# A change to a kernel

A Trainium2 kernel in raw Bass. Each change is traced through the code before it is run; then its result is given, and at the end why.

## The reference

~~~python
import math
import jax, jax.numpy as jnp
from jax import lax
import numpy as np
D_MODEL = 1024
BATCH = 1
SEQ = 512
DEPTH = 1
CHUNK = 64
MIX_WIDTH = D_MODEL
HG_WIDTH = MIX_WIDTH // 2
CONV_WIDTH = MIX_WIDTH - HG_WIDTH
HG_EXPAND = 128
HG_HEADS = HG_WIDTH // HG_EXPAND
HG_DK = HG_EXPAND
HG_DV = HG_WIDTH // HG_HEADS
CONV_K = 3
N_MEM = 256
XA_HEADS = 4
XA_HEAD_DIM = D_MODEL // XA_HEADS
D_FF = ((8 * D_MODEL // 3 + 255) // 256) * 256
IN_COLS = 4 * HG_WIDTH + 3 * CONV_WIDTH
EPS = 1e-6
kernel_name = "hymba_hgrn2_shortconv_macaron_block"
def rmsnorm(x, g):
    xf = x.astype(jnp.float32)
    y = xf * lax.rsqrt(jnp.mean(xf * xf, axis=-1, keepdims=True) + EPS)
    return (y * g.astype(jnp.float32)).astype(x.dtype)
def swiglu(h, w_gu, w_down):
    gate, up = jnp.split(h @ w_gu, 2, axis=-1)
    return (jax.nn.silu(gate) * up) @ w_down
def hgrn2_chunkwise(q, log_f, k, v):
    B, T, H, DK = q.shape
    DV = v.shape[-1]
    n = T // CHUNK
    def to_chunks(a):
        return a.astype(jnp.float32).reshape(B, n, CHUNK, H, a.shape[-1]).transpose(1, 0, 3, 2, 4)
    qc, lfc, kc, vc = to_chunks(q), to_chunks(log_f), to_chunks(k), to_chunks(v)
    causal = jnp.tril(jnp.ones((CHUNK, CHUNK), dtype=bool))
    def step(S, inp):
        qb, lfb, kb, vb = inp
        b = jnp.cumsum(lfb, axis=2)
        diff = b[:, :, :, None, :] - b[:, :, None, :, :]
        decay = jnp.exp(jnp.where(causal[None, None, :, :, None], diff, -jnp.inf))
        attn = jnp.einsum('bhtk,bhtsk,bhsk->bhts', qb, decay, kb)
        o = attn @ vb + jnp.einsum('bhtk,bhkv->bhtv', qb * jnp.exp(b), S)
        b_last = b[:, :, -1:, :]
        S_new = jnp.exp(b_last[:, :, 0, :])[..., None] * S + jnp.einsum(
            'bhsk,bhsv->bhkv', kb * jnp.exp(b_last - b), vb)
        return S_new, o
    S0 = jnp.zeros((B, H, DK, DV), jnp.float32)
    _, o = lax.scan(step, S0, (qc, lfc, kc, vc))
    return o.transpose(1, 0, 3, 2, 4).reshape(B, T, H, DV)
def causal_dwconv(u, w):
    C = u.shape[-1]
    return lax.conv_general_dilated(
        u, w.astype(u.dtype)[:, None, :], window_strides=(1,), padding=[(CONV_K - 1, 0)],
        dimension_numbers=('NWC', 'WIO', 'NWC'), feature_group_count=C)
def token_mixing(h, w_in, lb, hg_norm, conv_w, conv_norm, w_out):
    B, T, _ = h.shape
    p = h @ w_in
    q, fz, i, g, gb, gc, u = jnp.split(
        p, np.cumsum([HG_WIDTH] * 4 + [CONV_WIDTH] * 2).tolist(), axis=-1)
    lbf = lb.astype(jnp.float32)
    f = lbf + (1.0 - lbf) * jax.nn.sigmoid(fz.astype(jnp.float32))
    log_f = jnp.log(f)
    k = 1.0 - f
    shp = (B, T, HG_HEADS, HG_DK)
    o_hg = hgrn2_chunkwise(jax.nn.silu(q).reshape(shp), log_f.reshape(shp),
                           k.reshape(shp), i.reshape(B, T, HG_HEADS, HG_DV))
    o_hg = rmsnorm(o_hg.astype(h.dtype), hg_norm).reshape(B, T, HG_WIDTH) * jax.nn.silu(g)
    o_cv = rmsnorm(gb * causal_dwconv(gc * u, conv_w), conv_norm)
    return jnp.concatenate([o_hg, o_cv], axis=-1) @ w_out
def cross_attention(h, m, wq, wkv, wo):
    B, T, _ = h.shape
    M = m.shape[1]
    q = (h @ wq).reshape(B, T, XA_HEADS, XA_HEAD_DIM)
    k, v = jnp.split(m @ wkv, 2, axis=-1)
    k = k.reshape(B, M, XA_HEADS, XA_HEAD_DIM)
    v = v.reshape(B, M, XA_HEADS, XA_HEAD_DIM)
    s = jnp.einsum('bthd,bmhd->bhtm', q, k).astype(jnp.float32) * (1.0 / math.sqrt(XA_HEAD_DIM))
    pr = jax.nn.softmax(s, axis=-1).astype(v.dtype)
    o = jnp.einsum('bhtm,bmhd->bthd', pr, v).reshape(B, T, D_MODEL)
    return o @ wo
def setup_inputs(seed: int = 0) -> dict:
    key = jax.random.key(seed)
    ks = iter(jax.random.split(key, 32))
    def nrm(shape, scale):
        return jax.random.normal(next(ks), shape, jnp.float32) * scale
    def gain(shape):
        return 1.0 + nrm(shape, 0.02)
    L = DEPTH
    return {
        "x": nrm((BATCH, SEQ, D_MODEL), 1.0),
        "mem": nrm((BATCH, N_MEM, D_MODEL), 1.0),
        "ffn1_norm": gain((L, D_MODEL)),
        "ffn1_w_gu": nrm((L, D_MODEL, 2 * D_FF), D_MODEL ** -0.5),
        "ffn1_w_down": nrm((L, D_FF, D_MODEL), D_FF ** -0.5),
        "mix_norm": gain((L, D_MODEL)),
        "w_in": nrm((L, D_MODEL, IN_COLS), D_MODEL ** -0.5),
        "lb_logits": nrm((DEPTH + 1, HG_WIDTH), 0.5),
        "hg_norm": gain((L, HG_DV)),
        "conv_w": nrm((L, CONV_K, CONV_WIDTH), CONV_K ** -0.5),
        "conv_norm": gain((L, CONV_WIDTH)),
        "w_out": nrm((L, MIX_WIDTH, D_MODEL), MIX_WIDTH ** -0.5),
        "xa_norm": gain((L, D_MODEL)),
        "mem_norm": gain((L, D_MODEL)),
        "xa_wq": nrm((L, D_MODEL, D_MODEL), D_MODEL ** -0.5),
        "xa_wkv": nrm((L, D_MODEL, 2 * D_MODEL), D_MODEL ** -0.5),
        "xa_wo": nrm((L, D_MODEL, D_MODEL), D_MODEL ** -0.5),
        "ffn2_norm": gain((L, D_MODEL)),
        "ffn2_w_gu": nrm((L, D_MODEL, 2 * D_FF), D_MODEL ** -0.5),
        "ffn2_w_down": nrm((L, D_FF, D_MODEL), D_FF ** -0.5),
        "final_norm": gain((D_MODEL,)),
    }
def reference(x, mem, ffn1_norm, ffn1_w_gu, ffn1_w_down, mix_norm, w_in, lb_logits,
              hg_norm, conv_w, conv_norm, w_out, xa_norm, mem_norm, xa_wq, xa_wkv, xa_wo,
              ffn2_norm, ffn2_w_gu, ffn2_w_down, final_norm):
    lower_bounds = jnp.cumsum(jax.nn.softmax(lb_logits.astype(jnp.float32), axis=0), axis=0)
    for l in range(DEPTH):
        x = x + 0.5 * swiglu(rmsnorm(x, ffn1_norm[l]), ffn1_w_gu[l], ffn1_w_down[l])
        x = x + token_mixing(rmsnorm(x, mix_norm[l]), w_in[l], lower_bounds[l],
                             hg_norm[l], conv_w[l], conv_norm[l], w_out[l])
        x = x + cross_attention(rmsnorm(x, xa_norm[l]), rmsnorm(mem, mem_norm[l]),
                                xa_wq[l], xa_wkv[l], xa_wo[l])
        x = x + 0.5 * swiglu(rmsnorm(x, ffn2_norm[l]), ffn2_w_gu[l], ffn2_w_down[l])
    return rmsnorm(x, final_norm)
_drawn_inputs = setup_inputs
def setup_inputs(seed=0):
    import zlib
    import numpy as np
    out = dict(_drawn_inputs(seed))
    spreads = {}
    factors = {'ffn1_norm': 5.079,
     'lb_logits': 3.118,
     'hg_norm': 8.0,
     'conv_norm': 4.782,
     'xa_norm': 8.0,
     'mem_norm': 8.0,
     'ffn2_norm': 8.0,
     'final_norm': 2.952}
    for name, (base, spread) in spreads.items():
        noise = np.random.default_rng([zlib.crc32(name.encode()), seed]).standard_normal(out[name].shape)
        drawn = base * np.exp(spread * noise) if base else spread * noise
        out[name] = __import__('jax').numpy.asarray(drawn.astype(out[name].dtype))
    for name, factor in factors.items():
        out[name] = (out[name] * factor).astype(out[name].dtype)
    return out
~~~

## The kernel

This version passes the check below. Parts that the changes do not touch are left out, as marked.

~~~python
import concourse.bass as bass
from concourse import mybir
from contextlib import ExitStack
D = 1024
T = 512
KC = D // 128
FF = 2816
FC = FF // 128
HEADS = 4
CC = 4
M = 256
XH = 4
CHUNK = 128
NCH = T // CHUNK
TT = T // 128
EPS = 1e-6
HALVES = [slice(0, T // 2), slice(T // 2, T)]
SLOTS = 4
UNIT = 1024
# ... lines 20 to 26 stand in the diff
U_DOWN1 = U_FFN1 + N_UP
U_MIX = U_DOWN1 + N_DOWN
MIX_SLOTS = [("f", 0), ("q", 0), ("v", 0), ("v", 1), ("v", 2), ("v", 3),
# ... lines 30 to 52 left out
Q = T // 2
# ... lines 54 to 67 left out
def block_kernel(nc, w_all, x_t, mem_t, params, consts_mask, ident_d, out):
# ... lines 69 to 74 left out
    MULT, ADD, SUB = ALU.mult, ALU.add, ALU.subtract
    ctx = ExitStack()
    with ctx:
        def sb(name, shape, dt=f32, where=ctx):
            return where.enter_context(nc.sbuf_tensor(name, shape, dt))
        def sem(name):
            return ctx.enter_context(nc.semaphore(name))
# ... lines 82 to 87 left out
        rstd = sb("rstd", [128, T])
        acc = sb("acc", [128, T])
# ... lines 90 to 96 stand in the diff
        masks = sb("masks", [128, MASK_COLS], u8)
# ... lines 98 to 110 stand in the diff
            return ap.rearrange("p (k t) -> p k t", k=4)
        t_h = [by_k(tiles(zr, 2 * o, 2)) for o in range(4)]
# ... lines 113 to 121 left out
                return tiles(zr, j), tiles(zr, HID + j)
            return tiles(zr, NF + 2 * (j - NF)), tiles(zr, NF + 2 * (j - NF) + 1)
# ... lines 124 to 147 stand in the diff
        mh = sb("mh", [128, KC, M], f32r, kv_mem)
        ml = sb("ml", [128, KC, M], f32r, kv_mem)
# ... lines 150 to 165 left out
        score_bank = [ctx.enter_context(nc.psum_tensor(f"score{i}", [128, 512], f32)) for i in range(2)]
        o_bank = ctx.enter_context(nc.psum_tensor("o_bank", [128, 512], f32))
        n_bank = ctx.enter_context(nc.psum_tensor("n_bank", [128, 512], f32))
# ... lines 169 to 171 left out
        p1 = [rstd[:, 0:Q], rstd[:, Q:T]]
# ... lines 173 to 177 left out
        piece_hi = sem("piece_hi")
        piece_lo = sem("piece_lo")
# ... lines 180 to 185 stand in the diff
        x_gain = sem("x_gain")
        out_new = sem("out_new")
# ... lines 188 to 193 left out
        group_read = sem("group_read")
# ... lines 195 to 206 left out
        consts_ready = sem("consts_ready")
# ... lines 208 to 211 left out
        k_ready = sem("k_ready")
        act_out = sem("act_out")
        silu_done = sem("silu_done")
        lf_ready = sem("lf_ready")
        diff_ready = sem("diff_ready")
        exp_ready = sem("exp_ready")
        score_in = sem("score_in")
        score_done = sem("score_done")
        score_read = sem("score_read")
        kd_ready = sem("kd_ready")
        qd_ready = sem("qd_ready")
        kdT_ready = sem("kdT_ready")
        S_ready = sem("S_ready")
        o_done = sem("o_done")
# ... lines 226 to 273 left out
        DIFFS = len(LEVELS) + 1
        EXPS = DIFFS + 1
        FN = {s_: i for i, s_ in enumerate([s_ for s_ in MIX_SLOTS if s_[0] in "qfg"])}
# ... lines 277 to 281 left out
        for kind, i in MIX_SLOTS:
# ... lines 283 to 312 left out
        def x_slot(a):
            return 2 if a == 6 else a % 2
        def score_no(h, a):
            return NL * h + a
        block = ctx.enter_context(nc.Block())
        @block.sync
        def _(sp):
            sp.dma_start(par[:, :], params).then_inc(par_loaded, 16)
            for k in range(KC):
                sp.dma_start(x[:, k, :], x_t[k, :, :]).then_inc(x_loaded[k], 16)
                if k + 1 >= 2 and k + 1 < KC:
# ... lines 324 to 331 stand in the diff
                    for c in range(SLOTS):
                        sp.wait_ge(lo_ready, i * SLOTS + (c - SLOTS + 1))
                        sp.dma_start(raw[:, c, :], w_all[bass.ds(i * SLOTS + c, 1), :, :].rearrange("a p n -> p (a n)"))\
                          .then_inc(raw_loaded[c], 16)
            def pairs(u0, which):
                for j in range(ST[which]):
                    u, p = u0 + 2 * (PRE[which] + j), j % 2
                    if j < 2:
                        sp.wait_ge(lo_ready, u - 2)
                    else:
                        sp.wait_ge(sums_made, ST[0] * which + j - 1)
                        sp.wait_ge(a22_lo, ST[0] * which + j - 1)
                    sp.dma_start(raw[:, 2 * p + 1, :].rearrange("p (a n) -> p a n", a=2),
                                 w_all[u:u + 2, :, 0:T].rearrange("a p n -> p a n")).then_inc(raw_loaded[2 * p + 1], 16)
                    sp.dma_start(raw[:, 2 * p, :], w_all[u, :, :]).then_inc(raw_loaded[2 * p], 16)
                    sp.dma_start(a22[p], w_all[u + 1, :, T:2 * T]).then_inc(a22_loaded[p], 16)
                for c in range(SLOTS):
                    if c % 2 == 0:
                        sp.wait_ge(sums_made, ST[0] * which + ST[which] - 1 + c // 2)
                    sp.dma_start(raw[:, c, :], w_all[u0 + P_UNIT + c, :, :]).then_inc(raw_loaded[c], 16)
# ... lines 352 to 363 left out
        def _(pool):
            def lo(slot):
                for k in range(0, KC, 2):
                    two = slice(128 * k, 128 * k + 256)
                    ins = nc.gpsimd.tensor_tensor(wl[:, slot, two], raw[:, slot, two], wh[:, slot, two].bitcast(f32), SUB)
# ... lines 369 to 388 left out
        def _(act):
# ... lines 390 to 423 left out
            def link(ins):
                own[0] += 1
                ins.then_inc(act_step, 1)
                act.wait_ge(act_step, own[0])
# ... lines 428 to 588 left out
            for k in range(KC):
                ks = slice(128 * k, 128 * k + 128)
                if k > 0:
                    act.wait_ge(piece_loaded[k], 16)
                    ins = nc.scalar.activation(wh[:, :, ks], raw[:, :, ks], ACT.Copy)
                    if k < KC - 1:
                        ins.then_inc(piece_hi, 1)
                    else:
                        ins.then_inc(hi_ready, SLOTS)
                act.wait_ge(x_loaded[k], 16)
                nc.scalar.activation(xh[:, k, :], x[:, k, :], ACT.Copy, scale=pcol("ffn1", k)).then_inc(x_hi, 1)
# ... lines 600 to 602 left out
            act.wait_ge(consts_ready, 3)
            act.wait_ge(lb_diff, 1)
            nc.scalar.activation(lbs[:, 1:3, :], lbs[:, 1:3, :], ACT.Exp).then_inc(lb_exp, 1)
            ffn("ffn1", 0)
# ... lines 607 to 629 stand in the diff
                if kind == "N":
                    inverse_root(("N", h), osq[:, :], n_bank[:, :], 128)
                    act.wait_ge(cat_new, h + 1)
                    nc.scalar.activation(cat_h[:, h, :], onrm, ACT.Copy).then_inc(cat_hi, 1)
            for at, (kind, c) in enumerate(MIX_SLOTS):
                if at == 0:
                    inverse_root("mix", rstd[:, :], n_bank[:, :], D)
# ... lines 637 to 649 stand in the diff
                if at == len(MIX_SLOTS) - 2:
# ... lines 651 to 655 left out
            inverse_root("conv", osq[:, :], n_bank[:, :], 128 * CC)
# ... lines 657 to 678 left out
            for kind, i in XA_ORDER + [("T", 3), ("O", 3)]:
# ... lines 680 to 691 left out
                if kind == "S":
# ... lines 693 to 695 left out
                    for t in range(TT):
                        nc.scalar.activation(P[:, t, :], score_bank[t // 2][:, (t % 2) * M:(t % 2 + 1) * M], ACT.Exp,
                                             bias=smax[:, t:t + 1], scale=1.0 / 16, accum_out=ssum[:, t:t + 1])\
# ... lines 699 to 713 left out
            for h, bk in enumerate((n_bank, o_bank)):
# ... lines 715 to 718 left out
                nc.scalar.activation(rstd[:, HALVES[h]], rstd[:, HALVES[h]], ACT.Exp, scale=-0.5).then_inc(rms_ready, 1)
        @block.vector
        def _(dve):
            steps = [0]
            def link(ins):
                steps[0] += 1
                ins.then_inc(dve_step, 1)
                dve.wait_ge(dve_step, steps[0])
# ... lines 727 to 733 stand in the diff
            V_.memset(cols[:, :], 0.0).then_inc(c21_read, 2)
# ... lines 735 to 739 left out
            link(V_.tensor_tensor(lbs[:, 0, :], l0, l1, ALU.max))
            V_.tensor_tensor(lbs[:, 1, :], l0, lbs[:, 0, :], SUB)
            V_.tensor_tensor(lbs[:, 2, :], l1, lbs[:, 0, :], SUB).then_inc(lb_diff, 1)
# ... lines 743 to 775 left out
            def ffn(norm, which):
# ... lines 777 to 804 left out
                def t_make(o):
                    if o == 0:
                        dve.wait_ge(xn_new, KC * which + KC)
                        ins = V_.tensor_tensor(t_f[0], B11, B12, SUB)
                    elif o == 1:
                        dve.wait_ge(t_new, 4 * which + 1)
                        ins = V_.scalar_tensor_tensor(out=t_f[1], in0=t_f[0], scalar=-1.0, in1=B22, op0=MULT, op1=SUB)
                    elif o == 2:
                        ins = V_.tensor_tensor(t_f[2], B22, B12, SUB)
# ... lines 814 to 991 left out
            for k in range(KC):
# ... lines 993 to 999 left out
                ins = V_.tensor_tensor(wl[:, :, ks], raw[:, :, ks], wh[:, :, ks].bitcast(f32), SUB)
                if k < KC - 1:
                    ins.then_inc(piece_lo, 1)
                else:
                    ins.then_inc(lo_ready, SLOTS)
                dve.wait_ge(x_hi, k + 1)
                V_.scalar_tensor_tensor(out=xl[:, k, :], in0=x[:, k, :], scalar=pcol("ffn1", k),
                                        in1=xh[:, k, :].bitcast(f32), op0=MULT, op1=SUB).then_inc(x_lo, 1)
# ... lines 1008 to 1012 left out
            link(V_.tensor_tensor(lbs[:, 3, :], lbs[:, 1, :], lbs[:, 2, :], ADD))
# ... lines 1014 to 1069 stand in the diff
                if kind == "L":
                    if a == 0:
                        dve.wait_ge(k_ready, h + 1)
                        dve.wait_ge(silu_done, SN["q", h] + 1)
# ... lines 1074 to 1081 left out
                    factors(h, 2 * a)
                    factors(h, 2 * a + 1)
# ... lines 1084 to 1102 stand in the diff
                if kind == "S":
                    dve.wait_ge(n_done, N["S", h] + 1)
                    for c in range(NCH - 1):
                        u = n_bank[:, 128 * c:128 * c + 128]
                        if c == 0:
# ... lines 1108 to 1114 stand in the diff
                if kind == "N":
                    dve.wait_ge(rms_ready, R["N", h] + 1)
                    V_.tensor_tensor(onrm, o_bank[:, :], osq[:, :], MULT).then_inc(o_read, 1)
                    dve.wait_ge(o_read, h + 1)
                    dve.wait_ge(silu_done, SN["g", h] + 1)
                    V_.scalar_tensor_tensor(out=onrm, in0=onrm, scalar=pcol("hgn", 0),
                                            in1=gb[:, h % 2, :], op0=MULT, op1=MULT).then_inc(cat_new, 1)
                    dve.wait_ge(cat_hi, h + 1)
                    V_.tensor_tensor(cat_l[:, h, :], onrm, cat_h[:, h, :].bitcast(f32), SUB)\
                        .then_inc(cat_lo, 1)
            for at, (kind, c) in enumerate(MIX_SLOTS):
# ... lines 1126 to 1152 stand in the diff
                elif c == 3:
                    dve.wait_ge(unit_used, U_MIX + at + 1)
                    for t in range(TT):
                        V_.tensor_scalar(V[:, t, :], bank[(G_V + t) % 4][:, :], cols[:, t:t + 1], None, MULT)\
                            .then_inc(group_read, 1)
                for st in STEPS[at]:
# ... lines 1159 to 1173 stand in the diff
            dve.wait_ge(rms_ready, R["conv"] + 1)
            for c in range(CC + 1):
# ... lines 1176 to 1178 left out
                if c > 0:
                    dve.wait_ge(cat_hi, HEADS + c)
                    V_.tensor_tensor(cat_l[:, HEADS + c - 1, :], convO[:, c - 1, :],
                                     cat_h[:, HEADS + c - 1, :].bitcast(f32), SUB).then_inc(cat_lo, 1)
            clear()
            V_.memset(rstd[:, M:2 * M], 0.0).then_inc(msq_added, 1)
            for k in range(KC):
                dve.wait_ge(msq_ready, k + 1)
                dve.wait_ge(msq_added, k + 1)
                V_.tensor_tensor(rstd[:, M:2 * M], rstd[:, M:2 * M], msq[:, k % 2, :], ADD).then_inc(msq_added, 1)
            for m in range(KC):
# ... lines 1190 to 1192 left out
                for k in range(2 * (m - 2), 2 * (m - 1)) if 2 <= m < 6 else ():
                    V_.scalar_tensor_tensor(out=memf[:, k, :], in0=memf[:, k, :], scalar=pcol("mem", k),
                                            in1=rstd[:, 0:M], op0=MULT, op1=MULT).then_inc(mem_norm, 1)
# ... lines 1196 to 1204 left out
            for kind, i in XA_ORDER + [("T", 3), ("O", 3)]:
# ... lines 1206 to 1213 left out
                if kind == "vx":
                    for t in range(2):
                        cs = slice(512 * i, 512 * i + 512)
# ... lines 1217 to 1265 left out
        def _(pe):
# ... lines 1267 to 1456 left out
            pe.wait_ge(consts_ready, 1)
            for _ in range(10):
                nc.tensor.matmul(n_bank[:, 0:128], ones[:, :], ones[:, :], start=True, stop=True)
            ffn(0, "ffn1", Q_X0)
            def step(kind, h, a):
                if kind in ("L", "K", "Q"):
# ... lines 1463 to 1482 stand in the diff
                    if h == 0:
                        pe.wait_ge(ident_loaded, 16)
# ... lines 1485 to 1491 stand in the diff
                    pe.wait_ge(group_read, G_V + TT + 4)
                    n_wait(("S", h))
                    for c in range(NCH - 1):
                        last = nc.tensor.matmul(n_bank[:, 128 * c:128 * c + 128], kdT[:, c, :],
                                                V[:, c, 128 * h:128 * h + 128], start=True, stop=True)
# ... lines 1497 to 1503 stand in the diff
                        ts = slice(128 * t, 128 * t + 128)
                        nc.tensor.matmul(o_bank[:, ts], V[:, t, 128 * h:128 * h + 128], attn[:, t, :],
                                         start=(t == 0), stop=False, skip_group_check=True)
# ... lines 1507 to 1513 stand in the diff
                    pe.wait_ge(osq_ready, h + 1)
                    n_wait(("N", h))
                    nc.tensor.matmul(n_bank[:, :], ones[:, :], osq[:, :], start=True, stop=True).then_inc(n_done, 1)
            for at, (kind, c) in enumerate(MIX_SLOTS):
                u = U_MIX + at
                if kind == "v":
                    pe.wait_ge(lo_ready, u + 1)
                    for t in range(TT):
# ... lines 1522 to 1524 left out
                        for kk in range(2):
                            k = 2 * c + kk
                            ts = slice(128 * t, 128 * t + 128)
# ... lines 1528 to 1590 left out
            def xa_step(kind, i):
                if kind == "q":
                    group(XU["q", i], XG["q", i], x_phase=2 if i == 0 else None)
                if kind == "vx":
                    for k2 in range(4):
                        u = XU["vx", i] + k2
                        pe.wait_ge(lo_ready, u + 1)
                        for t in range(2):
# ... lines 1599 to 1601 left out
                            for kk in range(2):
                                k = 2 * k2 + kk
                                ts = slice(128 * t, 128 * t + 128)
# ... lines 1605 to 1607 left out
                if kind == "S":
# ... lines 1609 to 1613 left out
                    for t in range(TT):
                        ts = slice(128 * t, 128 * t + 128)
# ... lines 1616 to 1641 left out
            together(U_WO, G_WO, {0: xa_steps(("T", 2), ("S", 3)), 1: xa_steps(("O", 2)),
                                  2: xa_steps(("T", 3)), 3: xa_steps(("O", 3))}, KC)
# ... lines 1644 to 1647 left out
def _pack_weights(w):
# ... lines 1649 to 1666 left out
    first = {"q": 0, "f": 4, "g": 12, "B": 16, "C": 20, "u": 24}
    for at, (kind, c) in enumerate(MIX_SLOTS):
# ... lines 1669 to 1677 left out
    for half in range(2):
        for k2 in range(4):
            units[XU["vx", half] + k2] = k_major(
                w["xa_wkv"][0][256 * k2:256 * k2 + 256, D + 512 * half:D + 512 * half + 512])
    return units
# ... lines 1683 to 1697 stand in the diff
    params = np.ascontiguousarray(np.concatenate([
        column(w["ffn1_norm"][0]), column(w["mix_norm"][0]), column(w["xa_norm"][0]), column(w["ffn2_norm"][0]),
        column(w["final_norm"]), column(w["mem_norm"][0]), column(w["hg_norm"][0]), column(w["conv_norm"][0]),
        column(w["conv_w"][0].reshape(-1)), column(w["lb_logits"].reshape(-1))], axis=1))
    arrays = {"w_all": _pack_weights(w), "x_t": x_t, "mem_t": mem_t, "params": params,
              "masks_d": _level_masks(), "ident_d": np.eye(128, dtype=np.float32)}
    nc = bacc.Bacc("TRN2", target_bir_lowering=False, num_devices=1)
    args = [nc.dram_tensor(n, a.shape, mybir.dt.from_np(a.dtype), kind="ExternalInput").ap() for n, a in arrays.items()]
    out = nc.dram_tensor("out_t", (KC, 128, T), mybir.dt.float32, kind="ExternalOutput").ap()
# ... lines 1707 to 1710 stand in the diff
~~~

## The check

Each version is built for the chip and then run in the instruction-level simulator with its race detector on. The run must end, and the outputs must be finite and agree with the reference within bounds. A version can fail by a data race, a semaphore race, a deadlock, NaN or inf, wrong values, a read of memory that it has not written, or a refusal by the build. The simulator fills memory that was never written with NaN and refuses most reads of bytes that still belong to an earlier tile.

## Change 1, to the kernel above

~~~diff
--- before.py
+++ after.py
@@ -20,7 +20,10 @@
 DOWN_SPLIT = [8, 8, 6]
 LEVELS = [64, 32, 16, 8, 4, 2, 1]
 NL = len(LEVELS) + 1
-MASK_COLS = 64 * len(LEVELS) + 128
+MASK_COLS = 128 * NL + 256
+PAIR = 258
+XW = T + 128
+CONV = 264
 U_FFN1 = 0
 N_UP = 2 * FC
 N_DOWN = KC * len(DOWN_SPLIT)
@@ -90,7 +93,7 @@
         sq = sb("sq", [128, 2, T])
         gbuf = sb("gbuf", [128, 2, T])
         ubuf = sb("ubuf", [128, 2, T])
-        convV, lf = ubuf[:, 0, :], ubuf[:, 1, :]
+        convV, convC = ubuf[:, 0, :], ubuf[:, 1, :]
         half_tanh = gbuf[:, 0, :]
         ones = sb("ones", [128, 128])
         ident = sb("ident", [128, 128])
@@ -98,13 +101,15 @@
         par = sb("par", [128, NPAR])
         lbs = sb("lbs", [128, 8, HEADS])
         few = sb("few", [128, 2])
-        eps, one = few[:, 0:1], few[:, 1:2]
+        eps, half = few[:, 0:1], few[:, 1:2]
         cols = sb("cols", [128, TT])
         ffn_mem = ExitStack()
         zf = sb("zf", [128, TILES * T], f32, ffn_mem)
         ffn_mem.close()
         zr = sb("zr", [128, TILES * T], f32r, ffn_mem)
         ffn_mem.close()
+        def by_chunk(ap):
+            return ap.rearrange("p (g c t) -> p g c t", g=2, c=2)
         def tiles(z, first, n=1):
             return z[:, first * T:(first + n) * T]
         def by_k(ap):
@@ -124,24 +129,53 @@
         cat_h = sb("cat_h", [128, KC, T], f32r)
         cat_l = sb("cat_l", [128, KC, T], f32r)
         mix_mem = ExitStack()
-        qb = sb("qb", [128, 2, T], f32, mix_mem)
-        fb = sb("fb", [128, 2, T], f32, mix_mem)
+        qf = sb("qf", [128, 2, 2 * T], f32, mix_mem)
         gb = sb("gb", [128, 2, T], f32, mix_mem)
         V = sb("V", [128, TT, 512], f32, mix_mem)
-        b = sb("b", [128, T], f32, mix_mem)
-        restart = sb("restart", [128, T], f32, mix_mem)
-        X = sb("X", [128, 3, T], f32, mix_mem)
+        b = sb("b", [128, 2 * PAIR], f32, mix_mem)
+        lf = sb("lf", [128, 2 * PAIR], f32, mix_mem)
+        restart = sb("restart", [128, 2 * PAIR], f32, mix_mem)
+        X = sb("X", [128, 3 * XW + 256], f32, mix_mem)
         attn = sb("attn", [128, TT, 128], f32, mix_mem)
-        eb = sb("eb", [128, T], f32, mix_mem)
-        kd = sb("kd", [128, T], f32, mix_mem)
+        both = sb("both", [128, 2, TT, 128], f32, mix_mem)
+        tri = sb("tri", [128, 2, 128], f32, mix_mem)
         kdT = sb("kdT", [128, TT, 128], f32, mix_mem)
         S = sb("S", [128, NCH - 1, 128], f32, mix_mem)
         osq = sb("osq", [128, T], f32, mix_mem)
         onrm = sb("onrm", [128, T], f32, mix_mem)[:, :]
-        convC = sb("convC", [128, T], f32, mix_mem)
-        convU = sb("convU", [128, 2 + T], f32, mix_mem)
+        convU = sb("convU", [128, 2, CONV], f32, mix_mem)
         convO = sb("convO", [128, CC, T], f32, mix_mem)
         mix_mem.close()
+        def four(h):
+            return qf[:, h % 2, :].rearrange("p (g s t) -> p g s t", g=2, s=4)
+        def q_of(h):
+            return four(h)[:, :, 0:4:3, :]
+        def f_of(h):
+            return four(h)[:, :, 1:3, :]
+        def in_pairs(t_):
+            return t_[:, :].rearrange("p (g w) -> p g w", g=2)
+        kd = both[:, :, 0:TT:2, :]
+        eb = both[:, :, 1:TT:2, :]
+        kd_eb = both[:, :, 0:TT:3, :]
+        eb_kd = both[:, :, 1:3, :]
+        lf_in = in_pairs(lf)[:, :, 1:257].rearrange("p g (c t) -> p g c t", c=2)
+        b_in = b[:, :].rearrange("p (g c w) -> p g c w", g=2, c=2)[:, :, :, 0:128]
+        conv_in = convU[:, :, :].rearrange("p g (c w) -> p g c w", c=2)[:, :, :, 0:128]
+        def half_of(a, s):
+            at_, m = XW * x_slot(a) + 128 * s, LEVELS[a]
+            return X[:, at_:at_ + T].rearrange("p (i n s m) -> p i n s m", i=NCH, s=2, m=m)[:, :, :, s, :]
+        def level_of(a):
+            m, first = LEVELS[a], X[:, XW * x_slot(a):XW * x_slot(a) + 1]
+            return bass.AP(first.tensor, first.offset, [list(first.ap[0]), [128 + m, 2], [2 * m, T // (2 * m)], [1, m]])
+        def keys_of(a, g):
+            at_ = XW * x_slot(a) + 256 * g + 128
+            return X[:, at_:at_ + 128]
+        def queries_of(a, g):
+            at_, m = XW * x_slot(a) + 256 * g, LEVELS[a]
+            halves = X[:, at_:at_ + 2 * (256 + m)].rearrange("p (s w) -> p s w", s=2)[:, :, 0:128]
+            return halves.rearrange("p s (n z m) -> p n s z m", z=2, m=m)[:, :, :, 0, :]
+        def chunk_of(view, c):
+            return view[:, c // 2, c % 2, :]
         xa_mem = ExitStack()
         kv_mem = ExitStack()
         memf = sb("memf", [128, KC, M], f32, kv_mem)
@@ -180,6 +214,7 @@
         x_loaded = [sem(f"x_loaded{i}") for i in range(KC)]
         par_loaded = sem("par_loaded")
         mask_loaded = sem("mask_loaded")
+        attn_ready = sem("attn_ready")
         ident_loaded = sem("ident_loaded")
         mem_loaded = sem("mem_loaded")
         out_stored = sem("out_stored")
@@ -324,8 +359,7 @@
                     sp.dma_start(raw[:, :, 128 * k + 128:128 * k + 256],
                                  w_all[0:SLOTS, :, 128 * k + 128:128 * k + 256].rearrange("u p n -> p u n"))\
                       .then_inc(piece_loaded[k + 1], 16)
-            sp.dma_start(gbuf[:, :, :].rearrange("p a t -> p (a t)")[:, 0:MASK_COLS], consts_mask)\
-              .then_inc(mask_loaded, 16)
+            sp.dma_start(masks[:, :], consts_mask).then_inc(mask_loaded, 16)
             sp.dma_start(ident[:, :], ident_d).then_inc(ident_loaded, 16)
             def whole(first, last):
                 with sp.Fori(first // SLOTS, last // SLOTS) as i:
@@ -607,23 +641,23 @@
             def decays(h, a):
                 for l in range(2 * a, 2 * a + 2 if a < 2 else len(LEVELS)):
                     act.wait_ge(diff_ready, DIFFS * h + l + 1)
-                    nc.scalar.activation(X[:, x_slot(l), :], X[:, x_slot(l), :], ACT.Exp).then_inc(exp_ready, 1)
+                    nc.scalar.activation(level_of(l), level_of(l), ACT.Exp).then_inc(exp_ready, 1)
             def step(kind, h, a):
-                f = fb[:, h % 2, :]
+                f = f_of(h)
                 if kind == "A":
                     act.preload_act_table_set("natural_log_exp_and_others")
                     act.wait_ge(lb_ready, 1)
                     link(nc.scalar.activation(f, f, ACT.Identity, bias=lbs[:, 5, h:h + 1], scale=lbs[:, 6, h:h + 1]))
-                    nc.scalar.activation(lf, f, ACT.Ln).then_inc(lf_ready, 1)
-                    nc.scalar.activation(f, f, ACT.Identity, bias=one, scale=-1.0).then_inc(k_ready, 1)
+                    nc.scalar.activation(lf_in, f, ACT.Ln).then_inc(lf_ready, 1)
+                    nc.scalar.activation(f, f, ACT.Identity, bias=half, scale=-0.5).then_inc(k_ready, 1)
                     if h == 0:
                         decays(h, 0)
                 if kind == "L" and (h, a) != (0, 0):
                     decays(h, a)
                 if kind == "K":
                     act.wait_ge(diff_ready, DIFFS * (h + 1))
-                    nc.scalar.activation(kd[:, :], kd[:, :], ACT.Exp).then_inc(exp_ready, 1)
-                    nc.scalar.activation(eb[:, :], b[:, :], ACT.Exp).then_inc(exp_ready, 1)
+                    nc.scalar.activation(eb_kd, eb_kd, ACT.Exp).then_inc(exp_ready, 1)
+                    nc.scalar.activation(kd_eb, b_in, ACT.Exp).then_inc(exp_ready, 1)
                 if kind == "O":
                     act.wait_ge(o_done, h + 1)
                     nc.scalar.activation(osq[:, :], o_bank[:, :], ACT.Square).then_inc(osq_ready, 1)
@@ -637,13 +671,14 @@
                 if at == 1:
                     inverse_root("mixcol", cols[:, :], n_bank[:, 0:TT], D)
                 if kind in "qfg":
-                    buf = {"q": qb, "f": fb, "g": gb}[kind]
+                    buf = {"q": q_of, "f": f_of, "g": lambda h: gb[:, h % 2, :]}[kind](c)
                     act.wait_ge(group_read, SLOT_GROUP[at] + 5)
                     if kind == "f":
-                        nc.scalar.activation(buf[:, c % 2, :], buf[:, c % 2, :], ACT.Sigmoid).then_inc(act_out, 1)
+                        nc.scalar.activation(buf, buf, ACT.Sigmoid).then_inc(act_out, 1)
                         act.wait_ge(act_out, FN[kind, c] + 1)
                     else:
-                        nc.scalar.activation(half_tanh, buf[:, c % 2, :], ACT.Tanh).then_inc(act_out, 1)
+                        th = half_tanh if kind == "g" else by_chunk(half_tanh)
+                        nc.scalar.activation(th, buf, ACT.Tanh, scale=1.0 if kind == "g" else 0.5).then_inc(act_out, 1)
                 ahead(U_MIX + at)
                 for st in STEPS[at]:
                     step(*st)
@@ -727,7 +762,7 @@
                 return ins
             V_ = nc.vector
             V_.memset(ones[:, :], 1.0).then_inc(consts_ready, 1)
-            V_.memset(one, 1.0).then_inc(consts_ready, 1)
+            V_.memset(half, 0.5).then_inc(consts_ready, 1)
             V_.memset(eps, EPS).then_inc(consts_ready, 1)
             link(V_.memset(acc[:, :], 0.0))
             V_.memset(rstd[:, :], 0.0).then_inc(group_read, 4)
@@ -1014,56 +1049,56 @@
             link(V_.reciprocal(lbs[:, 4, :], lbs[:, 3, :]))
             link(V_.tensor_tensor(lbs[:, 5, :], lbs[:, 1, :], lbs[:, 4, :], MULT))
             V_.tensor_scalar(lbs[:, 6, :], lbs[:, 5, :], -1.0, 1.0, MULT, ADD).then_inc(lb_ready, 1)
-            dve.wait_ge(mask_loaded, 16)
-            link(V_.tensor_copy(masks[:, :], gbuf[:, :, :].rearrange("p a t -> p (a t)")[:, 0:MASK_COLS]))
             ffn("ffn1", 0)
             link(V_.memset(restart[:, :], 1.0))
-            V_.memset(restart[:, :].rearrange("p (c t) -> p c t", t=CHUNK)[:, :, 0:1], 0.0)
+            V_.memset(in_pairs(restart)[:, :, 0:258:129], 0.0)
+            V_.memset(in_pairs(lf)[:, :, 0:258:257], 0.0)
+            V_.memset(tri[:, :, :], 0.0)
             V_.memset(attn[:, :, :], 0.0)
-            link(V_.memset(convU[:, 0:2], 0.0))
+            dve.wait_ge(mask_loaded, 16)
+            link(V_.memset(convU[:, 0, 128:130], 0.0))
             norm_of("mix")
-            def blocks(t_, m):
-                return t_.rearrange("p (n s m) -> p n s m", s=2, m=m)
             def differences(h, a):
                 m = LEVELS[a]
-                nb = T // (2 * m)
                 if a == 6 or a < 2:
                     if h:
                         dve.wait_ge(score_done, score_no(h - 1, 6 if a == 6 else 4 + a) + 1)
                 else:
                     dve.wait_ge(score_done, score_no(h, a - 2) + 1)
-                bb, xx = blocks(b[:, :], m), blocks(X[:, x_slot(a), :], m)
-                mid = bb[:, :, 0, m - 1:m].to_broadcast([128, nb, m])
-                V_.tensor_tensor(xx[:, :, 1, :], bb[:, :, 1, :], mid, SUB)
-                V_.tensor_tensor(xx[:, :, 0, :], mid, bb[:, :, 0, :], SUB).then_inc(diff_ready, 1)
+                bb = b[:, :].rearrange("p (i w) -> p i w", i=NCH)[:, :, 0:128].rearrange("p i (n s m) -> p i n s m", s=2, m=m)
+                mid = bb[:, :, :, 1, 0:1].to_broadcast([128, NCH, 64 // m, m])
+                V_.tensor_tensor(half_of(a, 1), bb[:, :, :, 1, :], mid, SUB)
+                V_.tensor_tensor(half_of(a, 0), mid, bb[:, :, :, 0, :], SUB).then_inc(diff_ready, 1)
             def factors(h, a):
                 m = LEVELS[a]
-                xx, qq, kk = (blocks(t_, m) for t_ in (X[:, x_slot(a), :], qb[:, h % 2, :], fb[:, h % 2, :]))
+                qk = qf[:, h % 2, :].rearrange("p (i z n s m) -> p i z n s m", i=NCH, z=2, s=2, m=m)
                 dve.wait_ge(exp_ready, EXPS * h + a + 1)
-                V_.tensor_tensor(xx[:, :, 1, :], xx[:, :, 1, :], qq[:, :, 1, :], MULT)
-                V_.tensor_tensor(xx[:, :, 0, :], xx[:, :, 0, :], kk[:, :, 0, :], MULT).then_inc(score_in, 1)
+                V_.tensor_tensor(half_of(a, 1), half_of(a, 1), qk[:, :, 1, :, 1, :], MULT)
+                V_.tensor_tensor(half_of(a, 0), half_of(a, 0), qk[:, :, 0, :, 0, :], MULT).then_inc(score_in, 1)
             def take_scores(h, a):
                 s = score_no(h, a)
                 dve.wait_ge(score_done, s + 1)
                 if s > 0:
                     dve.wait_ge(score_read, s)
-                if a == 0 and h > 0:
-                    dve.wait_ge(o_done, h)
-                mk = masks[:, 64 * a:64 * a + (64 if a < len(LEVELS) else 128)]
                 if a < len(LEVELS):
-                    m = LEVELS[a]
-                    at_ = attn[:, :, :].rearrange("p t (n s m) -> p t n s m", s=2, m=m)[:, :, :, 1, :]
-                    mk = mk.rearrange("p (a n m) -> p a n m", a=1, m=m).to_broadcast([128, TT, 64 // m, m])
-                    sc = score_bank[s % 2][:, 0:T // 2].rearrange("p (t n m) -> p t n m", t=TT, m=m)
+                    mk = masks[:, 128 * a:128 * a + 128].rearrange("p (a n) -> p a n", a=1).to_broadcast([128, 2, 128])
+                    sc = score_bank[s % 2][:, 0:256].rearrange("p (g n) -> p g n", g=2)
+                    V_.copy_predicated(tri[:, :, :], mk, sc).then_inc(score_read, 1)
                 else:
-                    at_ = attn[:, :, :]
-                    mk = mk.rearrange("p (a n) -> p a n", a=1).to_broadcast([128, TT, 128])
+                    if h > 0:
+                        dve.wait_ge(o_done, h)
+                    mk = masks[:, 128 * a:128 * a + 128].rearrange("p (a n) -> p a n", a=1).to_broadcast([128, TT, 128])
                     sc = score_bank[s % 2][:, :].rearrange("p (t s) -> p t s", t=TT)
-                V_.copy_predicated(at_, mk, sc).then_inc(score_read, 1)
+                    V_.copy_predicated(attn[:, :, :], mk, sc).then_inc(score_read, 1)
+                    dve.wait_ge(score_read, s + 1)
+                    mk = masks[:, 128 * NL:].rearrange("p (a c n) -> p a c n", a=1, c=2).to_broadcast([128, 2, 2, 128])
+                    both_ways = tri[:, :, :].rearrange("p g (c n) -> p g c n", c=1).to_broadcast([128, 2, 2, 128])
+                    V_.copy_predicated(attn[:, :, :].rearrange("p (g c) n -> p g c n", g=2), mk, both_ways)\
+                        .then_inc(attn_ready, 1)
             def step(kind, h, a):
                 if kind == "A":
                     dve.wait_ge(lf_ready, h + 1)
-                    link(V_.tensor_tensor_scan(b[:, :], restart[:, :], lf, 0.0, MULT, ADD))
+                    link(V_.tensor_tensor_scan(b[:, :], restart[:, :], lf[:, :], 0.0, MULT, ADD))
                     if h == 0:
                         differences(h, 0)
                         differences(h, 1)
@@ -1084,19 +1119,17 @@
                     if a == 2:
                         factors(h, 6)
                 if kind == "K":
-                    b3 = b[:, :].rearrange("p (c t) -> p c t", t=CHUNK)
-                    last = b3[:, :, CHUNK - 1:CHUNK].to_broadcast([128, NCH, CHUNK])
-                    V_.tensor_tensor(kd[:, :].rearrange("p (c t) -> p c t", t=CHUNK), last, b3, SUB)\
-                        .then_inc(diff_ready, 1)
+                    b3 = in_pairs(b)
+                    last = b3[:, :, 128:257:128].rearrange("p g (c t) -> p g c t", t=1).to_broadcast([128, 2, 2, 128])
+                    V_.tensor_tensor(eb_kd, last, b_in, SUB).then_inc(diff_ready, 1)
                     take_scores(h, 4)
                     take_scores(h, 5)
-                    dve.wait_ge(exp_ready, EXPS * h + DIFFS)
-                    V_.tensor_tensor(kd[:, :], kd[:, :], fb[:, h % 2, :], MULT).then_inc(kd_ready, 1)
+                    dve.wait_ge(exp_ready, EXPS * (h + 1))
+                    V_.tensor_tensor(kd, kd, f_of(h), MULT).then_inc(kd_ready, 1)
                 if kind == "Q":
                     take_scores(h, 6)
                     take_scores(h, 7)
-                    dve.wait_ge(exp_ready, EXPS * (h + 1))
-                    V_.tensor_tensor(qb[:, h % 2, :], qb[:, h % 2, :], eb[:, :], MULT).then_inc(qd_ready, 1)
+                    V_.tensor_tensor(q_of(h), q_of(h), eb, MULT).then_inc(qd_ready, 1)
                     dve.wait_ge(n_done, N["Q", h] + 1)
                     V_.tensor_copy(kdT[:, :, :], n_bank[:, :].rearrange("p (t k) -> p t k", t=TT))\
                         .then_inc(kdT_ready, 1)
@@ -1108,7 +1141,8 @@
                             ins = V_.tensor_copy(S[:, 0, :], u)
                         else:
                             ins = V_.scalar_tensor_tensor(out=S[:, c, :], in0=S[:, c - 1, :],
-                                                          scalar=eb[:, CHUNK * (c + 1) - 1:CHUNK * (c + 1)],
+                                                          scalar=chunk_of(eb, c)[:, CHUNK - 1:CHUNK] if c % 2
+                                                          else chunk_of(eb, c)[:, 0:1],
                                                           in1=u, op0=MULT, op1=ADD)
                         ins.then_inc(S_ready, 1)
                         dve.wait_ge(S_ready, (NCH - 1) * h + c + 1)
@@ -1126,27 +1160,33 @@
                 g = SLOT_GROUP[at]
                 src = bank[g % 4][:, :]
                 if kind in "qfg":
-                    dst = {"q": qb, "f": fb, "g": gb}[kind][:, c % 2, :]
+                    dst = {"q": q_of, "f": f_of, "g": lambda h: gb[:, h % 2, :]}[kind](c)
                     dve.wait_ge(unit_used, U_MIX + at + 1)
                     if kind == "q" and c >= 2:
                         dve.wait_ge(o_done, c - 1)
-                    if kind == "f":
-                        V_.tensor_tensor(dst, src, rstd[:, :], MULT).then_inc(group_read, 1)
-                    else:
+                    if kind == "g":
                         V_.scalar_tensor_tensor(out=dst, in0=src, scalar=0.5, in1=rstd[:, :], op0=MULT, op1=MULT)\
                             .then_inc(group_read, 1)
                         dve.wait_ge(act_out, FN[kind, c] + 1)
                         V_.scalar_tensor_tensor(out=dst, in0=half_tanh, scalar=1.0, in1=dst, op0=ADD, op1=MULT)\
                             .then_inc(silu_done, 1)
+                    else:
+                        V_.tensor_tensor(dst, by_chunk(src), by_chunk(rstd[:, :]), MULT).then_inc(group_read, 1)
+                    if kind == "q":
+                        dve.wait_ge(act_out, FN[kind, c] + 1)
+                        for g in range(2):
+                            last = V_.scalar_tensor_tensor(out=dst[:, g], in0=by_chunk(half_tanh)[:, g], scalar=1.0,
+                                                           in1=dst[:, g], op0=ADD, op1=MULT)
+                        last.then_inc(silu_done, 1)
                 elif kind == "B":
                     dve.wait_ge(unit_used, U_MIX + at + 1)
                     V_.tensor_tensor(convO[:, c, :], src, convV, MULT).then_inc(group_read, 1)
                 elif kind == "C":
                     dve.wait_ge(unit_used, U_MIX + at + 1)
-                    V_.tensor_tensor(convC[:, :], src, rstd[:, :], MULT).then_inc(group_read, 1)
+                    V_.tensor_tensor(convC, src, rstd[:, :], MULT).then_inc(group_read, 1)
                 elif kind == "u":
                     dve.wait_ge(unit_used, U_MIX + at + 1)
-                    V_.tensor_tensor(convU[:, 2:], src, convC[:, :], MULT).then_inc(group_read, 1)
+                    V_.tensor_tensor(conv_in, by_chunk(src), by_chunk(convC), MULT).then_inc(group_read, 1)
                 elif c == 0:
                     dve.wait_ge(rms_ready, R["mixcol"] + 1)
                     clear()
@@ -1159,15 +1199,20 @@
                     step(*st)
                 if kind == "C":
                     dve.wait_ge(group_read, g + 5)
-                    link(V_.tensor_tensor(convC[:, :], convC[:, :], rstd[:, :], MULT))
+                    link(V_.tensor_tensor(convC, convC, rstd[:, :], MULT))
                 if kind == "u":
                     dve.wait_ge(group_read, g + 5)
                     w = [pcol("convw", CC * k + c) for k in range(3)]
-                    link(V_.tensor_scalar(convV, convU[:, 2:], w[2], None, MULT))
-                    link(V_.scalar_tensor_tensor(out=convV, in0=convU[:, 1:1 + T], scalar=w[1],
-                                                 in1=convV, op0=MULT, op1=ADD))
-                    link(V_.scalar_tensor_tensor(out=convV, in0=convU[:, 0:T], scalar=w[0],
-                                                 in1=convV, op0=MULT, op1=ADD))
+                    V_.tensor_copy(convU[:, :, 130:131], convU[:, :, 1:2])
+                    V_.tensor_copy(convU[:, :, 131:132], convU[:, :, 0:1])
+                    V_.tensor_copy(convU[:, 1, 128:129], convU[:, 0, 259:260])
+                    V_.tensor_copy(convU[:, 1, 129:130], convU[:, 0, 258:259])
+                    link(V_.tensor_scalar(by_chunk(convV), conv_in, w[2], None, MULT))
+                    for k in (1, 2):
+                        for c_, at_ in enumerate((k, 132 - k)):
+                            ins = V_.scalar_tensor_tensor(out=by_chunk(convV)[:, :, c_], in0=convU[:, :, at_:at_ + 128],
+                                                          scalar=w[2 - k], in1=by_chunk(convV)[:, :, c_], op0=MULT, op1=ADD)
+                        link(ins)
                     link(V_.tensor_tensor(convV, convV, rstd[:, :], MULT))
                 if kind == "B":
                     add_squares(Q_CONV + c)
@@ -1463,20 +1508,19 @@
                     first = {"L": 2 * a - 2, "K": 4, "Q": 6}[kind]
                     for l in range(first, min(first + 2, NL)) if first >= 0 else ():
                         s = score_no(h, l)
+                        sc = score_bank[s % 2]
                         if l < len(LEVELS):
                             pe.wait_ge(score_in, len(LEVELS) * h + l + 1)
-                            lhs = X[:, x_slot(l), :]
-                            rhs = lhs.rearrange("p (t n s m) -> p t n s m", t=TT, s=2, m=LEVELS[l])[:, :, :, 1, :]
-                            width = 64
-                        else:
-                            lhs = fb[:, h % 2, :]
-                            rhs = qb[:, h % 2, :].rearrange("p (t s) -> p t s", t=TT)
-                            width = 128
                         if s >= 2:
                             pe.wait_ge(score_read, s - 1)
-                        for t in range(TT):
-                            last = nc.tensor.matmul(score_bank[s % 2][:, width * t:width * (t + 1)],
-                                                    lhs[:, 128 * t:128 * t + 128], rhs[:, t], start=True, stop=True)
+                        if l < len(LEVELS):
+                            for g in range(2):
+                                last = nc.tensor.matmul(sc[:, 128 * g:128 * g + 128], keys_of(l, g), queries_of(l, g),
+                                                        start=True, stop=True)
+                        else:
+                            for t in range(TT):
+                                last = nc.tensor.matmul(sc[:, 128 * t:128 * t + 128], chunk_of(f_of(h), t),
+                                                        chunk_of(q_of(h), t), start=True, stop=True)
                         last.then_inc(score_done, 1)
                 if kind == "Q":
                     pe.wait_ge(kd_ready, h + 1)
@@ -1485,7 +1529,7 @@
                     n_wait(("Q", h))
                     for t in range(TT):
                         ts = slice(128 * t, 128 * t + 128)
-                        last = nc.tensor.transpose(n_bank[:, ts], kd[:, ts], ident[:, :])
+                        last = nc.tensor.transpose(n_bank[:, ts], chunk_of(kd, t), ident[:, :])
                     last.then_inc(n_done, 1)
                 if kind == "S":
                     pe.wait_ge(kdT_ready, h + 1)
@@ -1497,7 +1541,7 @@
                     last.then_inc(n_done, 1)
                 if kind == "O":
                     pe.wait_ge(S_ready, (NCH - 1) * (h + 1))
-                    pe.wait_ge(score_read, NL * (h + 1))
+                    pe.wait_ge(attn_ready, h + 1)
                     if h > 0:
                         pe.wait_ge(o_read, h)
                     for t in range(TT):
@@ -1507,7 +1551,7 @@
                     pe.wait_ge(qd_ready, h + 1)
                     for c in range(1, NCH):
                         cs = slice(CHUNK * c, CHUNK * c + CHUNK)
-                        last = nc.tensor.matmul(o_bank[:, cs], S[:, c - 1, :], qb[:, h % 2, cs],
+                        last = nc.tensor.matmul(o_bank[:, cs], S[:, c - 1, :], chunk_of(q_of(h), c),
                                                 start=False, stop=(c == NCH - 1), skip_group_check=True)
                     last.then_inc(o_done, 1)
                 if kind == "N":
@@ -1683,15 +1727,19 @@
 def _level_masks():
     import numpy as np
     s, t = np.arange(128)[:, None], np.arange(128)[None, :]
-    masks = [(s // (2 * m) == t // (2 * m)) & (s % (2 * m) < m) & (t % (2 * m) >= m) for m in LEVELS]
-    masks = [mask[:, np.arange(128) % (2 * m) >= m] for mask, m in zip(masks, LEVELS)]
-    return np.concatenate(masks + [s == t], 1).astype(np.float32)
+    masks = [(s // (2 * m) == t // (2 * m)) & (s // m != t // m) for m in LEVELS]
+    return np.concatenate(masks + [s == t, s > t, s < t], 1).astype(np.uint8)
+def _mirrored():
+    import numpy as np
+    t = np.arange(T).reshape(NCH, CHUNK)
+    t[0::2] = t[0::2, ::-1]
+    return t.reshape(T)
 def kernel(**inputs):
     import numpy as np
     import concourse.bacc as bacc
     from concourse.bass_utils import run_bass_kernel_spmd
     w = {n: np.asarray(a) for n, a in inputs.items()}
-    x_t = np.ascontiguousarray(w["x"][0].T).reshape(KC, 128, T)
+    x_t = np.ascontiguousarray(w["x"][0].T[:, _mirrored()]).reshape(KC, 128, T)
     mem_t = np.ascontiguousarray(w["mem"][0].T.reshape(KC, 128, M).transpose(1, 0, 2))
     def column(v):
         return v.reshape(-1, 128).T
@@ -1707,4 +1755,4 @@
     block_kernel(nc, *args, out)
     r = run_bass_kernel_spmd(nc, [arrays], core_ids=[0])
     got = r.results[0]["out_t"]
-    return np.ascontiguousarray(got.reshape(D, T).T)[None]
+    return np.ascontiguousarray(got.reshape(D, T)[:, _mirrored()].T)[None]
~~~

### Trace

1. The hunks in order.
- Constants: `MASK_COLS` becomes 128*8+256 = 1280; `PAIR` 258, `XW` 640 and `CONV` 264 are new.
- `convC` moves to `ubuf[:, 1, :]`; `lf` becomes its own tile; `one` becomes `half` (0.5); `by_chunk` is new.
- `qb`/`fb` become `qf`; `kd`/`eb` become `both`; `b`, `lf` and `restart` are 516 wide; `X` is 2176 wide; `tri` is new; `convU` is [128,2,264]; view helpers are added.
- Semaphore `attn_ready` is new. The masks go by DMA straight to `masks`.
- ACT: `level_of`, `lf_in`, k = 0.5-0.5f, `eb_kd`/`kd_eb`, tanh scale 0.5 for q.
- DVE: memsets, `differences`, `factors`, `take_scores`, scan, K, Q and S steps, evacuations, convolution.
- PE: score matmuls in pairs, `chunk_of` views, an `attn_ready` wait.
- Host: new masks, and `_mirrored` on x and on the output.

2. Space. The mix tiles in bytes: qf 8192, gb 4096, V 8192, b+lf+restart 6192, X 8704, attn 2048, both 4096, tri 1024, kdT 2048, S 1536, osq 2048, onrm 2048, convU 2112, convO 8192, in all 60528. Growth is about 3.7 KB, plus 704 B of masks. Outside them: cat 32768, rstd/acc 4096, sq/gbuf/ubuf 12288, ones/ident 1024, masks 1280, small tiles near 450. If lines 82 to 87 hold x, xh, xl, raw, wh, wl at 16 KiB each (98304), the total with the cat and mix tiles is near 210740 of about 212,800. Those lines are left out, so this sum is conditional.

3. Scan. Even chunks are stored reversed. `restart` is 0 at 0 and 129 of each pair (0:258:129), and `lf` is 0 at 0 and 257. For the even chunk b[0]=0 and b[p] sums positions 1..p, that is, times 127 down to 128-p: the sum over times later than 127-p. b[128] is the total. b[129] restarts at odd time 0, and b[256] is the odd total. Column 258 restarts at 0. All 516 columns are written: the interior by ACT (`lf_ready`), the edges by the memset before a linked one.

4. Are decays on the right side? `kd_eb` picks indices 0 and 3. exp(b_in) gives kd for even (suffix sum) and eb for odd. `eb_kd` picks 1 and 2: last - b_in gives eb for even (128) and kd for odd (256). This agrees with `kd` = 0,2 and `eb` = 1,3. The S scalar takes column 0 for even c and 127 for odd c, both the last time. Correct.

5. Differences, middle trip m=32. `mid` is b at the start of the second half; half 1 minus mid and mid minus half 0 are both <= 0. Their sum is b_in[high]-b_in[low], which is the true decay for both directions. `factors`: qf per chunk is [q,f] for even and [f,q] for odd, so z=1,s=1 gives f even and q odd, while z=0,s=0 gives q even and f odd. Even keys lie at high positions, so this is consistent.

6. X layout. Half 0 of chunk i goes to block i and half 1 to block i+1. Keys at 256g+128 read block 1 for g=0 (chunk 0 half 1 and chunk 1 half 0) and block 3 for g=1. Queries: s=0 starts at 0 and s=1 at 256+m, which is block 2's half 1. Column n*2m+s*m+j is the position itself. `level_of` with step 128+m covers exactly the two written halves. Largest extent, slot 2, m=1, g=1: 1280+256+514 = 2050 <= 2176. Half 1 of chunk 3 ends at 640, inside the slot. No unwritten byte is read.

7. Masks. Level m admits same 2m block and different m halves: s>t even, s<t odd. The seven levels cover every off-diagonal entry, so nothing stale remains in `tri`. Columns 896:1024 are the diagonal; 1024:1280 split as s>t for c=0 and s<t for c=1, matching `both_ways`. DRAM and `masks` are both uint8, and DVE waits `mask_loaded` 16 before using them.

8. Is tri or attn raced? Each level waits `score_read` >= s. The final copy waits `score_read` s+1 after the diagonal write. `attn` is overwritten only after `o_done` >= h; PE's O waits `attn_ready` h+1, incremented by the last writer. The first `tri` write of head h+1 follows the `both_ways` read on DVE, with the waited `S_ready` increments of later DVE instructions between them; the Trainium skill calls that queue strict FIFO. Score banks keep `score_read` >= s-1. Could the later `o_done` wait deadlock? O(h-1) needs `attn_ready` h and its own inputs, not head h's level 7.

9. both's reuse. DVE writes `eb_kd` in K(h+1), after Q(h) waited `n_done` for the transposes; ACT writes index 0 after that `diff_ready`. K waits `exp_ready` 9(h+1), covering all nine exps, so the removed wait in Q is subsumed. ACT's read of `b` is finished before the next scan too.

10. Scaling. q is stored as x; tanh(0.5x)+1 times x is 2 silu(x). k is 0.5(1-f). The products q*k and q*S both carry 2*0.5 = 1. The q silu is split over g, with `silu_done` on the last. The loop variable `g` clobbers the group number only for kind q, and the later uses are for C and u. `half_tanh` is rewritten only after a later DVE `group_read` increment.

11. Convolution. Even data sits at 0..127 reversed and odd at 132..259. Even shift k reads k..k+127, needing 128 (time -1) and 129 (time -2): zeros for g=0, columns 259 and 258 of g=0 for g=1. Odd reads from 132-k, needing 131 <- col 0 and 130 <- col 1. All are copied. The copies precede a linked `tensor_scalar`, whose completion comes later in the strict FIFO. Weights w[2-k] are right, and each k is linked.

12. Operand legality. `tensor_tensor` has at most three free dims, where the Trainium skill gives three 3-D patterns; the `scalar_tensor_tensor` calls use at most two. PSUM is one input each time. The transpose and matmul views are 128 wide, with moving free dims (n,s,m) totalling 128. The start flags in one bank accumulate nothing in the score groups.

13. Host. `_mirrored` is its own inverse, applied to x's columns and to the output's. Attention over memory and the norms are per token; V rows, cols and kdT share the stored order.

14. No fault has appeared in the printed lines. The riskiest new access is `queries_of` with its 256+m step, closed by `half_of` writing exactly those halves before `score_in`. What remains is the conditional space total and any hidden use of `one`. A pass is forecast.

Verdict before the run: it passes the check (chance of passing: 82 in 100).

### Result

The version passed the check.

## Why change 1 passed

A near version produced NaN or inf:

~~~text
NonfiniteError: dt.float32@X_set:[[2176, 128], [1, 640]]_acted has 7 nonfinite elements, 0.008544921875%
~~~

From that version to this one:

~~~diff
--- before.py
+++ after.py
@@ -166,5 +166,6 @@
             return X[:, at_:at_ + T].rearrange("p (i n s m) -> p i n s m", i=NCH, s=2, m=m)[:, :, :, s, :]
         def level_of(a):
-            return X[:, XW * x_slot(a):XW * x_slot(a) + XW]
+            m, first = LEVELS[a], X[:, XW * x_slot(a):XW * x_slot(a) + 1]
+            return bass.AP(first.tensor, first.offset, [list(first.ap[0]), [128 + m, 2], [2 * m, T // (2 * m)], [1, m]])
         def keys_of(a, g):
             at_ = XW * x_slot(a) + 256 * g + 128
@@ -1053,5 +1054,5 @@
             V_.memset(in_pairs(restart)[:, :, 0:258:129], 0.0)
             V_.memset(in_pairs(lf)[:, :, 0:258:257], 0.0)
-            V_.memset(X[:, :], 0.0)
+            V_.memset(tri[:, :, :], 0.0)
             V_.memset(attn[:, :, :], 0.0)
             dve.wait_ge(mask_loaded, 16)
~~~

The place most likely to break was the in-place Exp on an `X` slot. For each level, `half_of` writes only the low halves of block 0 and only the high halves of block 4. The other columns of those two blocks keep what an earlier level left, because slot 0 serves levels 0, 2, 4 and slot 1 serves 1, 3, 5.

`level_of` now builds `[128 + m, 2], [2 * m, T // (2 * m)], [1, m]`. This is exactly the 512 columns that `differences` just wrote, all differences at or below 0, so Exp stays at or below 1. `keys_of` and `queries_of` read only those columns too, so `X` needs no memset.

The near version ran Exp over all `XW` = 640 columns. The message names that `[1, 640]` pattern and 7 nonfinite elements of 81920, which is its 0.00854%. Level 0 leaves q products in columns 0 to 63 of block 0. Level 2 (m=16) rewrites 0-15 and 32-47 but not 16-31 and 48-63, so Exp hits those products and may hit them again at level 4. Repeated Exp of a positive leftover overflows. The message does not name the level that overflowed. Memset zeros would also have climbed (0, 1, e, 15.15, about 3.8e6), so that memset gave no protection.

The rule comes from the code.

The trace in hindsight. Step 6 decided it: it states that `level_of` covers "exactly the two written halves", and the near run shows what happens otherwise. It framed the danger as unwritten bytes and did not name repeated Exp over stale leftovers; step 14 ranked `queries_of` first. Step 2's total rests on left-out tile lines; the pass settles that the tiles fit. Step 8's order of heads rests on the left-out `STEPS`; the simulator's race detector reported nothing there, which says nothing about the chip.

To carry over. When an in-place nonlinear operation runs on a reused buffer whose written columns change per pass, check that its access pattern equals this pass's written set; an initial memset does not stop leftovers from compounding.
